# A change to a kernel

A Trainium2 kernel in Tile for eight cores. Each change is traced through the code before it is run; then its result is given, and at the end why.

## The inputs

From the reference program:

~~~python
D_MODEL = 2048
BATCH = 1
SEQ = 256
DEPTH = 1
H_A = 8
KV_A = 2
HPG_A = H_A // KV_A
HD_A = 128
L_CMP = 32
STRIDE_CMP = 16
L_SEL = 64
N_SEL = 8
WIN_A = 512
H_B = 8
KV_B = 2
HPG_B = H_B // KV_B
HD_B = 64
WIN_B = 128
H_C = 4
HD_C = 128
BLK_C = 256
TOPK_C = 3
Q_BLOCK = 128
GATHER_CHUNK = 64
N_GROUPS = 4
EXP_PER_GROUP = 8
N_EXPERTS = N_GROUPS * EXP_PER_GROUP
D_EXPERT = 256
TOPK_EXPERT = 2
LN_EPS = 1e-5
NEG_INF = -1e30
Q_A_W = H_A * HD_A
KV_A_W = 3 * 2 * KV_A * HD_A
GATE_A_W = 3 * H_A
Q_B_W = H_B * HD_B
KV_B_W = KV_B * HD_B
C_W = H_C * HD_C
MERGE_W = 3 * D_MODEL
IN_WIDTHS = (Q_A_W, KV_A_W, GATE_A_W, Q_B_W, KV_B_W, KV_B_W, C_W, C_W, C_W, MERGE_W)
D_IN = sum(IN_WIDTHS)
kernel_name = 'hybrid_nsa_swa_moba_hmoe'
~~~

The reference program's inputs, by name, type and shape, before any split over the cores:

~~~text
x: bfloat16 [1, 256, 2048]
w_in: bfloat16 [1, 2048, 11032]
nsa_cmp_pos: bfloat16 [1, 2, 32, 128]
nsa_cmp_w: bfloat16 [1, 2, 32, 128, 128]
sink_b: bfloat16 [1, 8]
w_br_a: bfloat16 [1, 1024, 2048]
w_br_b: bfloat16 [1, 512, 2048]
w_br_c: bfloat16 [1, 512, 2048]
w_out: bfloat16 [1, 2048, 2048]
ln1_g: bfloat16 [1, 2048]
ln1_b: bfloat16 [1, 2048]
w_group: bfloat16 [1, 2048, 4]
b_group: bfloat16 [1, 4]
w_router: bfloat16 [1, 2048, 32]
b_router: bfloat16 [1, 32]
w_gate: bfloat16 [1, 32, 2048, 256]
w_up: bfloat16 [1, 32, 2048, 256]
w_down: bfloat16 [1, 32, 256, 2048]
ln2_g: bfloat16 [1, 2048]
ln2_b: bfloat16 [1, 2048]
~~~

## The kernel

This version passes the check below. Parts that the changes do not touch are left out, as marked.

~~~python
import contextlib
import numpy as np
import ml_dtypes
from concourse import mybir
import concourse.bass as bass
BF = mybir.dt.bfloat16
F32 = mybir.dt.float32
ACT = mybir.ActivationFunctionType
ALU = mybir.AluOpType
AX = mybir.AxisListType
ds = bass.ds
CORES = ("core_a", "core_b", "hbm")
G8 = [list(range(8))]
ALPHA = 2.0 ** 0.25
EPS = 1e-5
NEG = -1e30
CAP = 64
WBUFS = 12
INF = 4
ENGS = [mybir.EngineType.PE, mybir.EngineType.Activation, mybir.EngineType.DVE, mybir.EngineType.Pool, mybir.EngineType.SP]
def input_shard_spec():
    return {
        "w_br_a": (None, None, CORES),
        "w_br_b": (None, None, CORES),
        "w_br_c": (None, None, CORES),
        "w_out": (None, CORES, None),
        "w_gate": (None, CORES, None, None),
        "w_up": (None, CORES, None, None),
        "w_down": (None, CORES, None, None),
    }
def _const_table():
    i = np.arange(128)
    r, c = i[:, None], i[None, :]
    return np.concatenate([np.eye(128), (r < c % 32) & (r < 32), (r % 32 == c % 32) / 2048.0, r == c // 32], 1).astype(np.float32).astype(ml_dtypes.bfloat16)
def _index_table():
    out = np.zeros((8, 16), np.int32)
    out[:, 0] = [1536, 1792, 2048, 2304, 1024, 1280, 768, 3096]
    out[:, 1] = [2584, 2968, 0, 384, 3352, 3736, 4120, 4504]
    out[:, 2] = [2 + 16, 2 + 16, 2 + 16, 3 + 16, 3 + 16, 3 + 16, 12, 13]
    for pid in range(8):
        for r in range(8):
            m3 = 3 if pid in (2, 3) else 0
            out[pid, 3 + r] = ((pid + r // 2) & (3 - m3)) + (m3 & (r % 3))
    return out
def _scale_table():
# ... lines 46 to 59 left out
def kernel(tc, ins, outs):
    nc = tc.nc
    SYNC = mybir.DependencyInfo(mybir.DependencyClass.Sync, mybir.DependencyReason.DATA)
    cb_d = nc.inline_tensor(_const_table(), name="const_bf_tab")
    tab_d = nc.inline_tensor(_index_table(), name="index_tab")
    sc_d = nc.inline_tensor(_scale_table(), name="scale_tab")
    with contextlib.ExitStack() as es:
        wp = es.enter_context(tc.sbuf_pool(name="wp", bufs=WBUFS))
        one = es.enter_context(tc.sbuf_pool(name="one", bufs=1))
        psp = es.enter_context(tc.psum_pool(name="psp", bufs=8))
        def bank(name, shape, dt=F32):
            return psp.tile(shape, dt, name=name, tag="bank")
        def wtile(name, shape):
            return wp.tile(shape, BF, name=name, tag="w")
# ... lines 74 to 76 left out
        def wload(out, in_, inflight=3):
            if tiny:
                tload(*tiny.pop(0))
            d = nc.sync.dma_start(out=out, in_=in_)
            if len(stream) >= inflight:
                tc.add_manual_dep(d.ins, stream[-inflight].ins.name, SYNC, reason="pace")
            if hold:
                tc.add_manual_dep(d.ins, hold.pop(), SYNC, reason="exchange first")
            stream.append(d)
            return d
        def sload(out, in_):
            nc.scalar.dma_start(out=out, in_=in_)
        def tload(out, in_):
            nc.sync.dma_start(out=out, in_=in_)
        xn = one.tile([128, 2, 2048], BF, name="xn", tag="N")
        xv = ins["x"][0].rearrange("(c p) d -> p c d", p=128)
        cb = one.tile([128, 384], BF, name="cb")
        sload(cb[:, 0:128], cb_d[:, 0:128])
        for c in range(2):
            for hb in range(2):
                sload(xn[:, c, hb * 1024:hb * 1024 + 1024], xv[:, c, hb * 1024:hb * 1024 + 1024])
        idb, tri, blkb = [cb[:, i * 128:i * 128 + 128] for i in range(3)]
        ones = one.tile([128, 128], BF, name="ones")
        nc.gpsimd.memset(ones[:], 0.0)
        nc.gpsimd.memset(ones[0:32], 1.0)
        iot = one.tile([128, CAP, 4], BF, name="iot")
        nc.gpsimd.iota(iot[:], pattern=[[1, CAP], [0, 4]], base=0, channel_multiplier=0, allow_small_or_imprecise_dtypes=True)
        key = one.tile([128, 256], F32, name="key", tag="s3")
        nc.gpsimd.iota(key[:], pattern=[[1, 256]], base=0, channel_multiplier=0, allow_small_or_imprecise_dtypes=True)
        kce = one.tile([128, 15], F32, name="kce")
        nc.gpsimd.iota(kce[:], pattern=[[16, 15]], base=31, channel_multiplier=0, allow_small_or_imprecise_dtypes=True)
        sc = one.tile([128, 12], F32, name="sc")
        class Regs:
            def __init__(self, eng):
                self.pid = eng.partition_id()
                self.made = {}
            def __getattr__(self, k):
                if k not in self.made:
                    sa, pid = nc.s_assert_within, self.pid
                    self.made[k] = {
                        "grp": lambda: sa(pid >> 2, 0, 1),
                        "hlf": lambda: sa(pid >> 1, 0, 3),
                        "par": lambda: sa(pid & 1, 0, 1),
                        "six": lambda: sa((self.hlf + 1) >> 2, 0, 1),
                        "two": lambda: sa((self.hlf + 3) >> 2, 0, 1),
                        "mid": lambda: sa((self.hlf & 1) - self.six, 0, 1),
                        "four": lambda: sa(pid & 3, 0, 3),
                        "third": lambda: sa((pid * 11) >> 5, 0, 2),
                    }[k]()
                return self.made[k]
        def late_sc():
            nc.scalar.dma_start(out=sc[:], in_=sc_d[ds(Regs(nc.scalar).pid, 1), :, :].rearrange("a p f -> p (a f)"))
        rok = sc[:, 5:6]
        def table(eng, pid_, col, lo, hi):
            return eng.value_load(tab_d[ds(pid_, 1), col:col + 1], min_val=lo, max_val=hi)
        rs = Regs(nc.sync)
        pid = rs.pid
        col_a = table(nc.sync, pid, 0, 0, 3096)
        col_b = table(nc.sync, pid, 1, 0, 4504)
        wv = ins["w_in"][0].rearrange("(k p) c -> p k c", p=128)
        wia = wtile("wia", [128, 16, 256])
        for q in range(4):
            wload(wia[:, 4 * q:4 * q + 4], wv[:, 4 * q:4 * q + 4, ds(col_a, 256)], 5)
        lnr = one.tile([4, 4, 512], BF, name="lnr", tag="s7")
        for i, nm in enumerate(("ln1_g", "ln1_b", "ln2_g", "ln2_b")):
            tiny.append((lnr[:, i], ins[nm][0].rearrange("(q f) -> q f", q=4)))
        sel4 = one.tile([4, 128], BF, name="sel4")
        tiny.append((sel4[:], cb_d[0:4, 384:512]))
        snk = one.tile([128, 8], BF, name="snk")
        tiny.append((snk[:], ins["sink_b"][0:1, :].partition_broadcast(128)))
        wib = []
        for q in range(2):
            t = wtile(f"wib{q}", [128, 8, 384])
            for hf in range(2):
                kk = 8 * q + 4 * hf
                wload(t[:, 4 * hf:4 * hf + 4], wv[:, kk:kk + 4, ds(col_b, 384)], INF)
            wib.append(t)
        cw = one.tile([128, 2, 4, 128], BF, name="cw", tag="s4")
        for kv in range(2):
            wload(cw[:, kv], ins["nsa_cmp_w"][0, kv].rearrange("l d e -> d l e")[:, ds(pid * 4, 4), :], INF)
        cp8 = one.tile([8, 128], BF, name="cp8")
        for kv in range(2):
            tiny.append((cp8[kv * 4:kv * 4 + 4, :], ins["nsa_cmp_pos"][0, kv][ds(pid * 4, 4), :]))
        wga = one.tile([128, 16, 24], BF, name="wga")
        wload(wga[:], wv[:, :, 2560:2584], INF)
        def wquarter(t, v, n=16):
            for q in range(0, n, 4):
                wload(t[:, q:q + 4], v[:, q:q + 4], INF)
        wmg = []
        def load_mg(i):
            t = wtile(f"wmg{i}", [128, 16, 256])
            for q in range(0, 16, 4):
                wload(t[:, q:q + 4], wv[:, q:q + 4, ds(4888 + i * 2048 + pid * 256, 256)], INF)
            wmg.append(t)
        load_mg(0)
        rb = one.tile([128, 36], BF, name="rb")
        tiny.append((cb[:, 128:384], cb_d[:, 128:384]))
        tiny.append((rb[:, 0:4], ins["b_group"][0:1, :].partition_broadcast(128)))
        tiny.append((rb[:, 4:36], ins["b_router"][0:1, :].partition_broadcast(128)))
        load_mg(1)
        load_mg(2)
# ... lines 178 to 181 left out
        wbc = one.tile([128, 4, 256], BF, name="wbc")
# ... lines 183 to 187 left out
        cf = one.tile([128, 256], F32, name="cf")
        idf, blk = cf[:, 0:128], cf[:, 128:256]
        wrf = one.tile([128, 8, 2, 32], BF, name="wrf")
        wload(wrf[:], ins["w_router"][0].rearrange("(c p j) e -> p c j e", p=128, j=2), INF)
        wgf = one.tile([128, 8, 2, 4], BF, name="wgf")
        wload(wgf[:], ins["w_group"][0].rearrange("(c p j) e -> p c j e", p=128, j=2), INF)
        wg, wu, wd = [None] * 4, [None] * 4, [None] * 4
        def after(op, n=INF):
            hold.extend([op.ins.name] * n)
        def load_gu(e):
            for nm, lst in (("w_gate", wg), ("w_up", wu)):
                lst[e] = wtile(f"{nm}{e}", [128, 16, 256])
                for q in range(4):
                    pieces.append((lst[e], ins[nm][0, e].rearrange("(k p) c -> p k c", p=128), 4 * q))
        def load_pieces(n):
            for t, v, q in pieces[:n]:
                wload(t[:, q:q + 4], v[:, q:q + 4], INF)
            del pieces[:n]
        pieces = []
        def load_down():
            for e in range(4):
                wd[e] = wtile(f"wdn{e}", [128, 2, 4, 2, 256])
            for h in range(2):
                for e in range(4):
                    v = ins["w_down"][0, e].rearrange("(k p) (q h c) -> p k q h c", p=128, q=4, h=2)
                    for f in range(2):
                        wload(wd[e][:, f, :, h], v[:, f, :, h], INF)
        load_gu(0)
        load_gu(1)
        load_pieces(12)
        late_sc()
        es.enter_context(tc.manual_schedule(engines={mybir.EngineType.PE, mybir.EngineType.Activation,
                                                     mybir.EngineType.DVE, mybir.EngineType.Pool}))
        wrm = one.tile([128, 512], BF, name="wrm", tag="th0")
        nc.vector.memset(wrm[:], 0.0)
        def warm(n, after=None):
            pw_ = bank("pwarm", [128, 512])
            for _ in range(n):
                nc.tensor.matmul(pw_[:], lhsT=wrm[:, 0:128], rhs=wrm[:], start=True, stop=True)
        warm(7)
        rt = Regs(nc.tensor)
        i_qa = table(nc.tensor, rt.pid, 2, 12, 19)
        for k_ in ("grp", "par", "six", "two"):
            getattr(rt, k_)
        xT = one.tile([128, 16, 256], BF, name="xT", tag="X")
        for c in range(2):
            for hb in range(2):
                pt = bank("pxt", [128, 8, 128], BF)
                for j in range(8):
                    k = hb * 8 + j
                    nc.tensor.transpose(pt[:, j, :], xn[:, c, k * 128:(k + 1) * 128], idb)
                dst = xT[:, hb * 8:hb * 8 + 8, c * 128:(c + 1) * 128]
                if hb == 0:
                    nc.vector.tensor_copy(dst, pt[:])
                else:
                    nc.scalar.copy(dst, pt[:])
        bias = one.tile([128, 926], BF, name="bias", tag="s6")
        b_n0, b_n1 = bias[:, 0:128], bias[:, 128:384]
        b_c = [bias[:, 384:399], bias[:, 399:414]]
        b_b1, b_cc = bias[:, 414:670], bias[:, 670:926]
        dist = one.tile([128, 256], F32, name="dist", tag="sg0")
        far = one.tile([128, 256], F32, name="far", tag="sg1")
        def alibi(out, keys, n, t, slope):
            d = dist[:, 0:n]
            nc.vector.tensor_scalar(d, keys, sc[:, t:t + 1], sc[:, slope:slope + 1], op0=ALU.subtract, op1=ALU.mult)
            nc.vector.scalar_tensor_tensor(out, d, NEG, d, op0=ALU.mult, op1=ALU.min)
        def biases():
            alibi(b_n0, key[:, 0:128], 128, 8, 6)
            alibi(b_n1, key[:], 256, 9, 6)
            for i in range(2):
                alibi(b_c[i], kce[:], 15, 8 + i, 6)
            alibi(b_cc, key[:], 256, 10, 7)
            nc.vector.tensor_scalar(far[:], key[:], sc[:, 8:9], NEG, op0=ALU.is_le, op1=ALU.mult)
            nc.vector.tensor_tensor(b_b1, b_n1, far[:], op=ALU.add)
        zs = one.tile([128, 6, 256], BF, name="zs", tag="s5")
        nc.gpsimd.memset(zs[:, 5:6], 0.0)
        zb = one.tile([128, 8, 256], BF, name="zb", tag="zb")
        rv, ra, rp = Regs(nc.vector), Regs(nc.scalar), Regs(nc.gpsimd)
        selx = one.tile([128, 4, 128], BF, name="selx", tag="th1")
        nc.gpsimd.memset(selx[:], 0.0)
        for q in range(4):
            nc.gpsimd.tensor_copy(selx[:, q, 32 * q:32 * q + 32], idb[:, ds(rp.four * 32, 32)])
        om = one.tile([128, 640], BF, name="om")
        nc.gpsimd.memset(om[64:128, 384:640], 0.0)
        onef = one.tile([128, 128], F32, name="onef")
        nc.gpsimd.memset(onef[:], 1.0)
        mhalf = one.tile([128, 1], F32, name="mhalf")
        nc.gpsimd.memset(mhalf[:], -0.5)
        zr = one.tile([128, 24, 256], BF, name="zr", tag="Z")
        zra, zrb = zr[:, 0:16].rearrange("p (r a) t -> p r a t", a=2), zr[:, 16:24]
        cva = one.tile([128, 8, 62], F32, name="cva", tag="s8")
        tg = one.tile([128, 3, 2, 256], BF, name="tg")
        gate_work = [(i, m, q) for i in range(3) for q in range(2) for m in range(2)]
        pgs = {}
        def merge_gates(n):
            for _ in range(n):
                i, m, q = gate_work.pop(0)
                if q == 0:
                    pgs[i, m] = bank("pg", [128, 256])
                for k in range(8 * q, 8 * q + 8):
                    nc.tensor.matmul(pgs[i, m][:], lhsT=wmg[i][:, k, m * 128:(m + 1) * 128], rhs=xT[:, k, :],
                                     start=(k == 0), stop=(k == 15))
                if q == 1:
                    nc.scalar.activation(tg[:, i, m], pgs[i, m][:], ACT.Tanh, scale=0.5)
        def zdyn(b, t0=0, n=256):
            tt = slice(t0, t0 + n) if isinstance(t0, int) else ds(t0, n)
            return zr[:, ds(b, 1), tt].rearrange("p a t -> p (a t)")
        nmx = one.tile([128, 9], F32, name="nmx")
        sm = one.tile([128, 9], F32, name="sm")
        rr = one.tile([128, 9], F32, name="rr")
        widths = [15, 128, 128, 15, 256, 256, 128, 256, 256]
        pb = [one.tile([128, w], BF, name=f"pb{u}") for u, w in enumerate(widths)]
        def pu(u):
            return pb[u][:]
        def logits(ps, b, q, k):
            nc.tensor.matmul(ps, lhsT=idb, rhs=b, start=True, stop=False)
            nc.tensor.matmul(ps, lhsT=q, rhs=k, start=False, stop=True)
        def softmax(u, src):
            nc.scalar.activation(pu(u), src, ACT.Exp, bias=nmx[:, u:u + 1], accum_out=sm[:, u:u + 1])
        def finish(us, gate=None, step=1):
            sl = slice(us[0], us[-1] + 1, step)
            nc.vector.reciprocal(rr[:, sl], sm[:, sl])
            if gate is not None:
                nc.vector.tensor_tensor(rr[:, sl], rr[:, sl], gate, op=ALU.mult)
            for u in us:
                eng = nc.gpsimd if u == 7 else nc.vector
                eng.tensor_scalar(pu(u), pu(u), rr[:, u:u + 1], None, op0=ALU.mult)
        def negmax(sl, src):
            nc.vector.tensor_reduce(nmx[:, sl], src, axis=AX.X, op=ALU.max, negate=True)
        pT = one.tile([128, 11, 128], BF, name="pT", tag="s2")
        tu = [(4, 0), (4, 1), (5, 0), (5, 1), (1, 0), (2, 0), (8, 0), (8, 1), (6, 0), (7, 0), (7, 1)]
        idx = {ub: n for n, ub in enumerate(tu)}
        def transposes(lo, hi, eng):
            pt = bank("ptr", [128, hi - lo, 128], BF)
            for n in range(lo, hi):
                u, kk = tu[n]
                nc.tensor.transpose(pt[:, n - lo, :], pu(u)[:, kk * 128:(kk + 1) * 128], idb)
            eng(pT[:, lo:hi], pt[:])
        with tc.collective(replica_groups=G8, shared_outs=[zr[:], cva[:]], sems=3) as cc:
            pza = [bank(f"pza{j}", [128, 256]) for j in range(2)]
            for k, j in [(k, j) for k in range(12) for j in range(2)] + [(k, j) for j in range(2) for k in range(12, 16)]:
                nc.tensor.matmul(pza[j][:], lhsT=wia[:, k, j * 128:(j + 1) * 128], rhs=xT[:, k, :],
                                 start=(k == 0), stop=(k == 15))
            nc.scalar.mul(zs[:, 0], pza[0][:], sc[:, 0:1])
            nc.vector.tensor_scalar(zs[:, 1], pza[1][:], sc[:, 1:2], None, op0=ALU.mult)
            inc = cc.remote_dma_broadcast_einops(zra, zs[:, 0:2], remote_sem=cc.sems[0], repeat="R p a f -> S p R a f")
            zbsel = []
            zeng = [nc.vector, nc.scalar, nc.gpsimd] * 3
            for r in range(8):
                zbsel.append(table(zeng[r], (rv, ra, rp)[r % 3].pid, 3 + r, 0, 3))
            biases()
            nc.gpsimd.tensor_copy(idf, idb)
            nc.gpsimd.tensor_copy(blk, blkb)
            pzb = [bank(f"pzb{j}", [128, 1, 256]) for j in range(3)]
            for k, j in [(k, j) for k in range(12) for j in range(3)] + [(k, j) for j in range(3) for k in range(12, 16)]:
                nc.tensor.matmul(pzb[j][:, 0, :], lhsT=wib[k // 8][:, k % 8, j * 128:(j + 1) * 128],
                                 rhs=xT[:, k, :], start=(k == 0), stop=(k == 15))
            nc.vector.tensor_scalar(zs[:, 2], pzb[0][:, 0], sc[:, 2:3], None, op0=ALU.mult)
            nc.scalar.mul(zs[:, 3], pzb[1][:, 0], sc[:, 3:4])
            nc.vector.tensor_scalar(zs[:, 4], pzb[2][:, 0], sc[:, 4:5], None, op0=ALU.mult)
            for r in range(8):
                src = zs[:, ds(zbsel[r] + 2, 1), :].rearrange("p a t -> p (a t)")
                (zeng[r].copy if zeng[r] is nc.scalar else zeng[r].tensor_copy)(zb[:, r, :], src)
            inc2 = cc.remote_dma_broadcast_einops(zrb, zb[:], remote_sem=cc.sems[1], rearrange="R p S f -> S p R f")
            lnq = one.tile([128, 4, 512], BF, name="lnq", tag="s8b")
            plns = [bank("pln", [128, 512]) for _ in range(4)]
            for i in range(4):
                nc.tensor.matmul(plns[i][:], lhsT=sel4[:], rhs=lnr[:, i], start=True, stop=True)
            pxo = bank("pxo", [128, 512])
            own = xn[:, ds(rt.grp, 1), :].rearrange("p a c -> p (a c)")
            for q in range(4):
                nc.tensor.matmul(pxo[:], lhsT=selx[:, q], rhs=own[:, q * 512:q * 512 + 512], start=(q == 0), stop=(q == 3))
            pcp = bank("pcp", [128, 8], BF)
            nc.tensor.transpose(pcp[:], cp8[:], idb[0:8, 0:8])
            cpT = one.tile([128, 8], BF, name="cpT")
            nc.scalar.copy(cpT[:], pcp[:])
            cc.wait_inc(cc.sems[0], inc, acquire=[zr[:, 0:16]])
            pcv = bank("pcv", [128, 2, 31])
            for kv in range(2):
                for lq in range(4):
                    nc.tensor.matmul(pcv[:, kv, 0:30], lhsT=cw[:, kv, lq, :],
                                     rhs=zr[:, 8 + 2 * kv:10 + 2 * kv, ds(rt.pid * 4 + lq, 15, step=16)],
                                     start=(lq == 0), stop=(lq == 3))
                for lq in range(4):
                    nc.tensor.matmul(pcv[:, kv, 30:31], lhsT=cw[:, kv, lq, :], rhs=cpT[:, kv * 4 + lq:kv * 4 + lq + 1],
                                     start=(lq == 0), stop=(lq == 3))
            cvs = one.tile([128, 62], F32, name="cvs")
            nc.vector.tensor_copy(cvs[:], pcv[:].rearrange("p a b -> p (a b)"))
            inc3 = cc.remote_dma_broadcast_einops(cva[:], cvs[:], remote_sem=cc.sems[2], repeat="R p f -> S p R f")
            vn = one.tile([128, 4, 2, 128], BF, name="vn", tag="s3")
            pvt = bank("pvt", [128, 2, 2, 128], BF)
            for i, b in ((0, rt.grp + 2), (1, rt.grp + 6)):
                for kk in range(2):
                    nc.tensor.transpose(pvt[:, i, kk, :], zdyn(b, kk * 128, 128), idb)
            nc.scalar.copy(vn[:, 0:2], pvt[:, 0:2])
            pvb = bank("pvb", [128, 2, 64])
            for kk in range(2):
                nc.tensor.matmul(pvb[:, kk, :], lhsT=zr[:, 15, kk * 128:(kk + 1) * 128], rhs=cb[:, ds(rt.grp * 64, 64)], start=True, stop=True)
            nc.scalar.copy(vn[:, 3, :, 0:64], pvb[:])
            pqb = bank("pqb", [64, 256])
            nc.tensor.matmul(pqb[:], lhsT=cb[:, ds(rt.grp * 64, 64)], rhs=zr[:, 14, :], start=True, stop=True)
            kbt = one.tile([64, 256], BF, name="kbt")
            nc.scalar.copy(kbt[:], pqb[:])
            xres = one.tile([128, 2, 256], F32, name="xres", tag="s1")
            nc.scalar.mul(xres[:].rearrange("p h f -> p (h f)"), pxo[:], ALPHA)
            for i in range(4):
                (nc.vector.tensor_copy if i < 3 else nc.scalar.copy)(lnq[:, i], plns[i][:])
            pga = bank("pga", [128, 2, 24])
            for c in range(2):
                for k in range(16):
                    nc.tensor.matmul(pga[:, c, :], lhsT=xT[:, k, c * 128:(c + 1) * 128], rhs=wga[:, k, :],
                                     start=(k == 0), stop=(k == 15))
            ga = one.tile([128, 2, 24], F32, name="ga")
            nc.scalar.activation(ga[:], pga[:], ACT.Tanh, scale=0.5)
            gs = one.tile([128, 2, 3], F32, name="gs")
            nc.vector.tensor_scalar(gs[:], ga[:, :, ds(rv.pid * 3, 3)], 0.5, 0.5, op0=ALU.mult, op1=ALU.add)
            nc.vector.tensor_tensor(gs[:, 0, 0:1], gs[:, 0, 0:1], rok, op=ALU.mult)
            skf = one.tile([128, 2], F32, name="skf")
            nc.vector.tensor_scalar(skf[:, 0:1], snk[:, ds(rv.pid, 1)], 1.0, None, op0=ALU.mult)
            nc.vector.tensor_scalar(skf[:, 1:2], skf[:, 0:1], -1.0, None, op0=ALU.mult)
            pgb = bank("pgb", [128, 2, 4, 128], BF)
            for i in range(2):
                lv = lnq[:, i].rearrange("p (h f j) -> p h j f", h=2, j=2)
                for h in range(2):
                    for j in range(2):
                        nc.tensor.transpose(pgb[:, i, 2 * h + j, :], lv[:, h, j], idb)
            gbf = one.tile([128, 2, 4, 4], F32, name="gbf")
# ... lines 415 to 417 left out
            q0, q1 = zdyn(i_qa, 0, 128), zdyn(i_qa, 128, 128)
            k0, k1 = zdyn(rt.grp), zdyn(rt.grp + 4)
            s1 = bank("s1", [128, 2, 256])
            logits(s1[:, 0, :], b_n1, q1, k0)
            logits(s1[:, 1, :], b_n1, q1, k1)
            negmax(slice(4, 6), s1[:])
            s0 = bank("s0", [128, 2, 128])
            logits(s0[:, 0, :], b_n0, q0, zdyn(rt.grp, 0, 128))
            logits(s0[:, 1, :], b_n0, q0, zdyn(rt.grp + 4, 0, 128))
            pqq = bank("pqq", [64, 256])
            nc.tensor.matmul(pqq[:], lhsT=cb[:, ds(rt.par * 64, 64)], rhs=zdyn(rt.six + 16), start=True, stop=True)
            softmax(4, s1[:, 0, :])
            softmax(5, s1[:, 1, :])
            negmax(slice(1, 3), s0[:])
            softmax(1, s0[:, 0, :])
            softmax(2, s0[:, 1, :])
            qb = one.tile([64, 256], BF, name="qb")
            nc.vector.tensor_copy(qb[:], pqq[:])
            s3 = bank("s3", [128, 256])
            logits(s3[:], b_cc, zdyn(rt.six + 20, nc.s_assert_within(rt.par * 128, 0, 128), 128), zdyn(rt.grp + 21))
            merge_gates(2)
            s2 = bank("s2", [128, 384])
# ... lines 440 to 442 left out
        cvr = one.tile([128, 2, 31], F32, name="cvr")
        nc.vector.tensor_reduce(cvr[:].rearrange("p a b -> p (a b)"), cva[:].rearrange("p r f -> p f r"), axis=AX.X, op=ALU.add)
        kvcT = one.tile([128, 2, 15], BF, name="kvcT")
        for kv in range(2):
            nc.vector.tensor_scalar(kvcT[:, kv, :], cvr[:, kv, ds(rv.grp * 15, 15)], cvr[:, kv, 30:31], None, op0=ALU.add)
        finish((4, 5), gs[:, 1, 1:3])
        s4 = bank("s4", [128, 2, 16])
        logits(s4[:, 0, 0:15], b_c[0], q0, kvcT[:, 0, :])
        logits(s4[:, 1, 0:15], b_c[1], q1, kvcT[:, 0, :])
        negmax(slice(0, 4, 3), s4[:, :, 0:15])
        softmax(0, s4[:, 0, 0:15])
# ... lines 454 to 456 left out
        vcn = one.tile([15, 128], BF, name="vcn")
# ... lines 458 to 468 left out
        pcT = one.tile([15, 2, 128], BF, name="pcT")
# ... lines 470 to 475 left out
        esk = one.tile([128, 2], F32, name="esk")
        nc.scalar.activation(esk[:], nmx[:, 6:8], ACT.Exp, bias=skf[:, 0:1])
        pvt2 = bank("pvt2", [128, 2, 128], BF)
        for kk in range(2):
            nc.tensor.transpose(pvt2[:, kk, :], zdyn(rt.two + 22, kk * 128, 128), idb)
        merge_gates(1)
        po = bank("po", [128, 256])
        for c in range(2):
            mm = []
            for br, u in ((0, 1 + 3 * c), (1, 2 + 3 * c)):
                for kk in range(c + 1):
                    mm.append((vn[:, br, kk, :], pT[:, idx[(u, kk)], :]))
            mm.append((vcn[:], pcT[:, c, :]))
            for n, (l, r) in enumerate(mm):
                nc.tensor.matmul(po[:, c * 128:(c + 1) * 128], lhsT=l, rhs=r, start=(n == 0), stop=(n == len(mm) - 1))
        nc.vector.tensor_copy(om[:, 0:256], po[:])
        nc.vector.tensor_tensor(sm[:, 6:8], sm[:, 6:8], esk[:], op=ALU.add)
        finish((6, 7, 8))
        nc.scalar.copy(vn[:, 2], pvt2[:])
        merge_gates(1)
        transposes(6, 11, nc.vector.tensor_copy)
        oall = one.tile([128, 8, 640], BF, name="oall", tag="R1")
        with tc.collective(replica_groups=G8, shared_outs=[oall[:]], sems=2) as cc:
            inc2 = cc.remote_dma_broadcast_einops(oall[:, :, 0:256], om[:, 0:256], remote_sem=cc.sems[1], repeat="R p f -> S p R f")
            merge_gates(1)
            poc = bank("poc", [128, 128])
            for kk in range(2):
                nc.tensor.matmul(poc[:], lhsT=vn[:, 2, kk, :], rhs=pT[:, idx[(8, kk)], :], start=(kk == 0), stop=(kk == 1))
            nc.vector.tensor_copy(om[:, 256:384], poc[:])
            pob = bank("pob", [64, 256])
            nc.tensor.matmul(pob[:, 0:128], lhsT=vn[:, 3, 0, 0:64], rhs=pT[:, idx[(6, 0)], :], start=True, stop=True)
            for kk in range(2):
                nc.tensor.matmul(pob[:, 128:256], lhsT=vn[:, 3, kk, 0:64], rhs=pT[:, idx[(7, kk)], :], start=(kk == 0), stop=(kk == 1))
            nc.scalar.copy(om[0:64, 384:640], pob[:])
            inc = cc.remote_dma_broadcast_einops(oall[:, :, 256:640], om[:, 256:640], remote_sem=cc.sems[0], repeat="R p f -> S p R f")
            merge_gates(len(gate_work))
            gw = one.tile([128, 16, 36], F32, name="gw")
            cpr = one.tile([128, 2, 36], F32, name="cpr")
            bw = one.tile([128, 16, 36], F32, name="bw", tag="s2")
            cc.wait_inc(cc.sems[1], inc2, acquire=[oall[:, :, 0:256]])
            cc.wait_inc(cc.sems[0], inc, acquire=[oall[:, :, 256:640]])
        mg = one.tile([128, 2, 256], BF, name="mg")
        for m in range(2):
            cs = slice(m * 128, (m + 1) * 128)
            mu = one.tile([128, 3, 256], F32, name=f"mu{m}", tag=("mu", "zb")[m])
            for br in (0, 2, 1):
                pbr = bank("pbr", [128, 256])
                if br == 0:
                    mm = [(wba[:, h, cs], oall[:, h, 0:256]) for h in range(8)]
                elif br == 1:
                    mm = [(wbb[:, h, cs], oall[0:64, h, 384:640]) for h in range(8)]
                else:
                    mm = [(wbc[:, j, cs], oall[:, 2 * j:2 * j + 2, 256:384]) for j in range(4)]
                for n, (l, r) in enumerate(mm):
                    nc.tensor.matmul(pbr[:], lhsT=l, rhs=r, start=(n == 0), stop=(n == len(mm) - 1))
                nc.vector.scalar_tensor_tensor(mu[:, br], tg[:, br, m], 1.0, pbr[:], op0=ALU.add, op1=ALU.mult)
                if br == 2:
                    nc.gpsimd.tensor_tensor(mu[:, 0], mu[:, 0], mu[:, 2], op=ALU.add)
            nc.vector.tensor_tensor(mg[:, m], mu[:, 0], mu[:, 1], op=ALU.add)
        for i, t in ((0, gw), (1, bw)):
            gb_ = gbf[:, i].rearrange("p q a -> p (q a)").unsqueeze(2)
            nc.gpsimd.tensor_tensor(t[:, :, 0:4], wgf[:].rearrange("p c j e -> p (c j) e"), gb_.to_broadcast([128, 16, 4]), op=ALU.mult)
            nc.gpsimd.tensor_tensor(t[:, :, 4:36], wrf[:].rearrange("p c j e -> p (c j) e"), gb_.to_broadcast([128, 16, 32]), op=ALU.mult)
        def partial_half(nm, ysrc, h, lhs, rhs, early=False, add=False):
            pps_ = [bank(nm, [128, 2, 256]) for _ in range(4)]
            def mms(s2_, a, m):
                for q in range(4):
                    nc.tensor.matmul(pps_[s2_][32 * q:32 * q + 32, a], lhsT=lhs(m, 2 * s2_ + a), rhs=rhs(m, q, h),
                                     start=(m == 0), stop=(m == 1))
# ... lines 545 to 561 left out
        def send_half(cc, ysrc, ydst, h):
            return cc.remote_dma_broadcast_einops(ydst[:, h], ysrc[:, h], remote_sem=cc.sems[h], rearrange="R p S f -> S p R f")
        sq = one.tile([128, 256], F32, name="sq")
        def sum_half(nm, ydst, h):
            pys = bank(nm + "s", [128, 256])
            for r in range(8):
                nc.tensor.matmul(pys[:], lhsT=idb, rhs=ydst[:, h, r], start=(r == 0), stop=(r == 7))
            return pys
        def moment_half(pst, st, h):
            nc.tensor.matmul(pst[:], lhsT=blk, rhs=st[:, h], start=(h == 0), stop=(h == 1))
        def moments(nm, pst):
            nmean = one.tile([128, 1], F32, name=nm + "nmean")
            nc.vector.tensor_scalar(nmean[:], pst[:, 0:1], -1.0, None, op0=ALU.mult)
            var = one.tile([128, 1], F32, name=nm + "var")
            nc.vector.scalar_tensor_tensor(var[:], nmean[:], pst[:, 0:1], pst[:, 1:2], op0=ALU.mult, op1=ALU.add)
            nc.vector.tensor_scalar(var[:], var[:], 0.0, EPS, op0=ALU.max, op1=ALU.add)
            rstd = one.tile([128, 1], F32, name=nm + "rstd")
            nc.gpsimd.tensor_tensor(rstd[:], var[:], mhalf[:], op=ALU.pow)
            return nmean[:], rstd
        y1 = one.tile([128, 2, 8, 256], BF, name="y1", tag="N")
        ya1 = one.tile([128, 2, 8, 256], BF, name="ya1", tag="R2")
        with tc.collective(replica_groups=G8, shared_outs=[ya1[:]], sems=2) as cc:
            incs = []
            for h in range(2):
                last = partial_half("pw", y1, h, lambda m, s_: mg[:, m, 32 * s_:32 * s_ + 32],
                             lambda m, q, h: wo[:, m, q * 512 + h * 256:q * 512 + h * 256 + 256], h == 0)
                incs.append(send_half(cc, y1, ya1, h))
            after(last)
            load_gu(2)
            load_gu(3)
            load_pieces(8)
            for i, t in ((0, gw), (1, bw)):
                nc.vector.tensor_reduce(cpr[:, i], t[:].rearrange("p c e -> p e c"), axis=AX.X, op=ALU.add)
            warm(6)
            pcs = bank("pcs", [128, 72])
            nc.tensor.matmul(pcs[:], lhsT=onef[:], rhs=cpr[:].rearrange("p a b -> p (a b)"), start=True, stop=True)
            csum = one.tile([128, 36], F32, name="csum")
            nc.vector.tensor_scalar(csum[:], pcs[:, 0:36], 1.0 / 2048, None, op0=ALU.mult)
            crow = one.tile([128, 36], F32, name="crow")
            nc.vector.tensor_tensor(crow[:], pcs[:, 36:72], rb[:], op=ALU.add)
            for h in range(2):
                cc.wait_inc(cc.sems[h], incs[h], acquire=[ya1[:, h]])
        z1 = one.tile([128, 2, 256], F32, name="z1", tag="s3")
        zg = one.tile([128, 2, 256], F32, name="zg", tag="s5")
        zT = one.tile([128, 2, 2, 128], F32, name="zT", tag="s2")
        st1 = one.tile([128, 2, 2], F32, name="st1")
        plg = bank("plg", [128, 36])
        def z_half(h, pys):
            nc.vector.scalar_tensor_tensor(z1[:, h], pys[:], 0.5, xres[:, h], op0=ALU.mult, op1=ALU.add,
                                           accum_out=st1[:, h, 0:1])
            nc.scalar.activation(sq[:], z1[:, h], ACT.Square, accum_out=st1[:, h, 1:2])
            nc.gpsimd.tensor_tensor(zg[:, h], z1[:, h], lnq[:, 0, h * 256:(h + 1) * 256], op=ALU.mult)
        def zt_half(h):
            pzt = bank("pzt", [128, 2, 128])
            zv = z1[:, h].rearrange("p (f j) -> p j f", j=2)
            for j in range(2):
                nc.tensor.transpose(pzt[:, j, :], zv[:, j], idf)
            nc.vector.tensor_copy(zT[:, h], pzt[:])
        def logit_half(h):
            for j in range(2):
                for q in range(4):
                    nc.tensor.matmul(plg[32 * q:32 * q + 32, :], lhsT=zT[:, h, j, 32 * q:32 * q + 32], rhs=gw[:, 4 * q + 2 * h + j, :],
                                     start=(h == 0 and j == 0), stop=(h == 1 and j == 1))
        z_half(0, sum_half("l1", ya1, 0))
        warm(2)
        zt_half(0)
        pys = sum_half("l1", ya1, 1)
# ... lines 629 to 636 left out
        slg = one.tile([128, 36], F32, name="slg")
# ... lines 638 to 640 left out
        def bc(ap, n):
            return ap.unsqueeze(len(ap.shape)).to_broadcast(list(ap.shape) + [n])
        def small(nm, w, dt=F32):
            return one.tile([128, w], dt, name=nm)
        x1b = one.tile([128, 2, 256], BF, name="x1b", tag="x1b")
        t1 = one.tile([128, 2, 256], F32, name="t1", tag="s4")
        xall = one.tile([128, 2, 8, 256], BF, name="xall", tag="R1")
        cwr = one.tile([128, 8, 32], BF, name="cwr")
        x1f = one.tile([128, 2, 256], F32, name="x1f", tag="s1")
        with tc.collective(replica_groups=G8, shared_outs=[xall[:], cwr[:]], sems=3) as cc:
            incs = []
            def centre(h, gain, zg_, t_, nm_, eng=nc.vector):
                eng.scalar_tensor_tensor(t_[:, h], gain[:, h * 256:h * 256 + 256], nm_, zg_[:, h], op0=ALU.mult, op1=ALU.add)
            def shift(eng, h, t_, bias_, rstd_, out_):
                return eng.scalar_tensor_tensor(out_[:, h], t_[:, h], rstd_[:], bias_[:, h * 256:h * 256 + 256], op0=ALU.mult, op1=ALU.add)
            def send_x(h):
                incs.append(cc.remote_dma_broadcast_einops(xall[:, h], x1b[:, h], remote_sem=cc.sems[h], repeat="R p f -> S p R f"))
            centre(0, lnq[:, 0], zg, t1, nmean)
            centre(1, lnq[:, 0], zg, t1, nmean)
# ... lines 660 to 700 left out
            cc.wait_inc(cc.sems[2], inc3, acquire=[cwr[:]])
        warm(20)
        sel = one.tile([128, 8, 4], BF, name="sel")
        nc.vector.tensor_scalar(sel[:], cwr[:, :, ds(rv.pid * 4, 4)], 0.0, None, op0=ALU.is_gt)
        pps = bank("pps", [128, 8, 4])
        nc.tensor.matmul(pps[:], lhsT=tri, rhs=sel[:], start=True, stop=False)
        for s_ in range(7):
            nc.tensor.matmul(pps[:, s_ + 1:], lhsT=ones, rhs=sel[:, s_:s_ + 1].to_broadcast([128, 7 - s_, 4]), start=False, stop=(s_ == 6))
        pos = one.tile([128, 8, 4], F32, name="pos")
        nc.vector.tensor_scalar(pos[:], sel[:], -4096.0, 4096.0, op0=ALU.mult, op1=ALU.add)
        posb = one.tile([128, 8, 4], BF, name="posb")
        nc.vector.tensor_tensor(posb[:], pos[:], pps[:], op=ALU.add)
        cw4 = one.tile([128, 8, 4], BF, name="cw4")
        nc.vector.tensor_copy(cw4[:], cwr[:, :, ds(rv.pid * 4, 4)])
        iot4 = iot[:]
        def slots(posb_):
            gt = one.tile([128, 8, CAP, 4], BF, name="gt", tag="s7")
            for hf in range(2):
                ss = slice(4 * hf, 4 * hf + 4)
                nc.vector.tensor_tensor(gt[:, ss], iot4.unsqueeze(1).to_broadcast([128, 4, CAP, 4]),
                                        posb_[:, ss].unsqueeze(2).to_broadcast([128, 4, CAP, 4]), op=ALU.is_equal)
            gwt = one.tile([32, 8, 4, CAP], BF, name="gwt", tag="zb")
            nc.gpsimd.tensor_tensor(gwt[:].rearrange("p s e c -> p s c e"), gt[0:32],
                                    cw4[0:32].unsqueeze(2).to_broadcast([32, 8, CAP, 4]), op=ALU.mult)
            return gt, gwt
        def gather(gt):
            xg = one.tile([128, 16, 4 * CAP], BF, name="xg", tag="X")
# ... lines 728 to 746 left out
        most = one.tile([128, 1], F32, name="most")
        nc.vector.tensor_reduce(most[:], pct[:], axis=AX.X, op=ALU.max)
        mosti = one.tile([128, 1], mybir.dt.int32, name="mosti")
        nc.vector.tensor_copy(mosti[:], most[:])
        warm(3)
        xg = gather(gt)
        yg = one.tile([128, 2, 2, 4, 256], BF, name="yg", tag="N")
        aT = one.tile([128, 2, 2, 2 * CAP], BF, name="aT")
        korder = [4 * q + 2 * h + j for h in range(2) for q in range(4) for j in range(2)]
        def gate_up(pr, mid=None):
# ... lines 757 to 765 left out
            th = one.tile([128, 256], F32, name=f"th{pr}", tag=f"th{pr}")
            nc.scalar.activation(th[:], pgu[0][:], ACT.Tanh, scale=0.5)
            sg = one.tile([128, 256], F32, name=f"sg{pr}", tag=f"sg{pr}")
            nc.vector.scalar_tensor_tensor(sg[:], th[:], 1.0, pgu[0][:], op0=ALU.add, op1=ALU.mult)
            a_ = one.tile([128, 256], BF, name=f"a{pr}")
            nc.vector.tensor_tensor(a_[:], sg[:], pgu[1][:], op=ALU.mult)
            return a_
        def act_t(pr, a_):
            pat = bank("pat", [128, 2, 128], BF)
            for f in range(2):
                nc.tensor.transpose(pat[:, f], a_[:, f * 128:f * 128 + 128], idb)
            nc.vector.tensor_copy(aT[:, pr], pat[:])
# ... lines 778 to 793 left out
        def slots_t(gwt, tag=None):
            pgT = bank("pgT", [128, 2, 8, 32], BF)
            for pr in range(2):
                for s_ in range(8):
                    nc.tensor.transpose(pgT[:, pr, s_, :], gwt[:, s_, 2 * pr:2 * pr + 2, :].rearrange("p e s -> p (e s)"), idb[0:32, 0:32])
            gT = one.tile([128, 2, 8, 32], BF, name="gT", tag=tag or "gT")
            nc.scalar.copy(gT[:], pgT[:])
            return gT
# ... lines 802 to 804 left out
        y2 = one.tile([128, 2, 8, 256], BF, name="y2", tag="Z")
        ya2 = one.tile([128, 2, 8, 256], BF, name="ya2", tag="R2")
        def scatter(h):
            partial_half("pyc", y2, h, lambda pr, s_: gT[:, pr, s_, :], lambda pr, q, h: yg[:, pr, h, q])
        def overflow(hs):
            with tc.If(nmost > CAP):
                ov = one.tile([128, 4096], BF, name="ov", tag="X")
# ... lines 812 to 820 left out
                acc = one.tile([CAP, 2, 256], F32, name="acc", tag="s3")
                rgm = one.tile([128, 4], F32, name="rgm", tag="ga")
# ... lines 823 to 826 left out
                xc = one.tile([128, 8, 128], BF, name="xc", tag="zb")
                tho = one.tile([CAP, 2, 256], F32, name="tho", tag="s5")
                for p in range(256 // CAP - 1):
                    nc.vector.tensor_scalar(posx[:, :, 4 * p:4 * p + 4], posb[:], -float(CAP * (p + 1)), None, op0=ALU.add)
                with tc.For_i(0, nc.s_assert_within(((nmost + (CAP - 1)) >> 6) * 4 - 4, 0, npx)) as n:
                    e = nc.s_assert_within(n & 3, 0, 3)
                    nc.vector.tensor_tensor(gto, iot4[:, :, 0].unsqueeze(1).to_broadcast([128, 8, CAP]),
                                            posx[:, :, ds(n, 1)].to_broadcast([128, 8, CAP]), op=ALU.is_equal)
                    for s_ in range(8):
                        nc.vector.tensor_tensor(gtm[:, s_], gto[:, s_].unsqueeze(1).to_broadcast([128, 4, CAP]),
                                                rgm[:].unsqueeze(2).to_broadcast([128, 4, CAP]), op=ALU.mult)
                    nc.vector.tensor_tensor(gwo, gto[0:32], cw4[0:32, :, ds(e, 1)].to_broadcast([32, 8, CAP]), op=ALU.mult)
                    nc.vector.memset(acc[:], 0.0)
                    with tc.For_i(0, 4) as hj:
                        hh, jj = nc.s_assert_within(hj >> 1, 0, 1), nc.s_assert_within(hj & 1, 0, 1)
                        nc.vector.tensor_copy(xc[:], xall[:, ds(hh, 1), :, ds(jj * 128, 128)].rearrange("p a s f -> p (a s) f"))
                        px = bank("px", [128, 4, CAP])
                        for s_ in range(8):
                            nc.tensor.matmul(px[:], lhsT=xc[:, s_], rhs=gtm[:, s_], start=(s_ == 0), stop=(s_ == 7))
                        nc.vector.tensor_copy(xgo, px[:])
                        for g, nm in enumerate(("w_gate", "w_up")):
                            src = ins[nm][0, ds(e, 1)].rearrange("a (q r) c -> r (a q) c", q=4)
                            nc.sync.dma_start(out=wgu[:, g], in_=src[ds(hj * 128, 128)])
                        pgu = bank("pgu", [CAP, 2, 256])
                        for q in range(4):
# ... lines 852 to 861 left out
                    for q in range(4):
                        src = ins["w_down"][0, ds(e, 1)].rearrange("a (f r) c -> r (a f) c", f=2)
                        nc.sync.dma_start(out=wdo[:], in_=src[:, :, q * 512:q * 512 + 512])
                        for f in range(2):
                            nc.tensor.matmul(pdo[:], lhsT=aTo[:, f], rhs=wdo[:, f], start=(f == 0), stop=(f == 1))
                        nc.scalar.copy(yx[:, q], pdo[:])
                    with tc.For_i(0, 8) as s_:
                        pgo = bank("pgo", [CAP, 32], BF)
                        nc.tensor.transpose(pgo[:], gwo[:, ds(s_, 1)].rearrange("p a c -> p (a c)"), idb[0:32, 0:32])
                        nc.scalar.copy(gTo, pgo[:])
                        pso = bank("pso", [128, 2, 256])
                        for q in range(4):
                            nc.tensor.matmul(pso[32 * q:32 * q + 32], lhsT=gTo, rhs=yx[:, q], start=True, stop=True)
                        dst = y2[:, hs, ds(s_, 1)].rearrange("p h a f -> p h (a f)")
                        nc.vector.tensor_tensor(dst, dst, pso[:, hs], op=ALU.add)
        with tc.collective(replica_groups=G8, shared_outs=[ya2[:]], sems=2) as cc:
# ... lines 878 to 892 left out
        z2 = one.tile([128, 2, 256], F32, name="z2", tag="s3")
        z2g = one.tile([128, 2, 256], F32, name="z2g", tag="s5")
        st2 = one.tile([128, 2, 2], F32, name="st2")
        for h in range(2):
            pys = pys0 if h == 0 else sum_half("l2", ya2, 1)
            nc.vector.scalar_tensor_tensor(z2[:, h], x1f[:, h], ALPHA, pys[:], op0=ALU.mult, op1=ALU.add, accum_out=st2[:, h, 0:1])
            nc.scalar.activation(sq[:], z2[:, h], ACT.Square, accum_out=st2[:, h, 1:2])
            nc.gpsimd.tensor_tensor(z2g[:, h], z2[:, h], lnq[:, 2, h * 256:(h + 1) * 256], op=ALU.mult)
            if h == 0:
                pst2 = bank("l2p", [128, 2])
            moment_half(pst2, st2, h)
        nmean2, rstd2 = moments("l2", pst2)
        ob = one.tile([128, 2, 256], BF, name="ob", tag="x1b")
        t2 = one.tile([128, 2, 256], F32, name="t2", tag="s4")
        oa = one.tile([128, 2, 8, 256], BF, name="oa", tag="R1")
        with tc.collective(replica_groups=G8, shared_outs=[oa[:]], sems=2) as cc:
# ... lines 909 to 911 left out
            for h in range(2):
                nc.vector.scalar_tensor_tensor(ob[:, h], t2[:, h], rstd2[:], lnq[:, 3, h * 256:h * 256 + 256], op0=ALU.mult, op1=ALU.add)
                incs.append(cc.remote_dma_broadcast_einops(oa[:, h], ob[:, h], remote_sem=cc.sems[h], repeat="R p f -> S p R f"))
            for h in range(2):
                cc.wait_inc(cc.sems[h], incs[h], acquire=[oa[:, h]])
# ... lines 917 to 922 left out
~~~

## The check

Each version is built for the chip and then run in the instruction-level simulator with its race detector on. The run must end, and the outputs must be finite and agree with the reference within bounds. A version can fail by a data race, a semaphore race, a deadlock, NaN or inf, wrong values, a read of memory that it has not written, or a refusal by the build. The simulator fills memory that was never written with NaN and refuses most reads of bytes that still belong to an earlier tile. Tile gives a tile its slot at its first write; tiles of one tag take their slots in the order in which the code first writes them, while other ready work may be reordered; a deadlock over slots is found when the kernel is built.

## Change 1, to the kernel above

~~~diff
--- before.py
+++ after.py
@@ -124,8 +124,6 @@
                         "third": lambda: sa((pid * 11) >> 5, 0, 2),
                     }[k]()
                 return self.made[k]
-        def late_sc():
-            nc.scalar.dma_start(out=sc[:], in_=sc_d[ds(Regs(nc.scalar).pid, 1), :, :].rearrange("a p f -> p (a f)"))
         rok = sc[:, 5:6]
         def table(eng, pid_, col, lo, hi):
             return eng.value_load(tab_d[ds(pid_, 1), col:col + 1], min_val=lo, max_val=hi)
@@ -215,7 +213,6 @@
         load_gu(0)
         load_gu(1)
         load_pieces(12)
-        late_sc()
         es.enter_context(tc.manual_schedule(engines={mybir.EngineType.PE, mybir.EngineType.Activation,
                                                      mybir.EngineType.DVE, mybir.EngineType.Pool}))
         wrm = one.tile([128, 512], BF, name="wrm", tag="th0")
@@ -224,6 +221,12 @@
             pw_ = bank("pwarm", [128, 512])
             for _ in range(n):
                 nc.tensor.matmul(pw_[:], lhsT=wrm[:, 0:128], rhs=wrm[:], start=True, stop=True)
+        rv, ra, rp = Regs(nc.vector), Regs(nc.scalar), Regs(nc.gpsimd)
+        nc.scalar.dma_start(out=sc[:], in_=sc_d[ds(ra.pid, 1), :, :].rearrange("a p f -> p (a f)"))
+        zbsel = []
+        zeng = [nc.vector, nc.scalar, nc.gpsimd] * 3
+        for r in range(8):
+            zbsel.append(table(zeng[r], (rv, ra, rp)[r % 3].pid, 3 + r, 0, 3))
         warm(7)
         rt = Regs(nc.tensor)
         i_qa = table(nc.tensor, rt.pid, 2, 12, 19)
@@ -254,15 +257,13 @@
         def biases():
             alibi(b_n0, key[:, 0:128], 128, 8, 6)
             alibi(b_n1, key[:], 256, 9, 6)
-            for i in range(2):
-                alibi(b_c[i], kce[:], 15, 8 + i, 6)
             alibi(b_cc, key[:], 256, 10, 7)
             nc.vector.tensor_scalar(far[:], key[:], sc[:, 8:9], NEG, op0=ALU.is_le, op1=ALU.mult)
             nc.vector.tensor_tensor(b_b1, b_n1, far[:], op=ALU.add)
+        biases()
         zs = one.tile([128, 6, 256], BF, name="zs", tag="s5")
         nc.gpsimd.memset(zs[:, 5:6], 0.0)
         zb = one.tile([128, 8, 256], BF, name="zb", tag="zb")
-        rv, ra, rp = Regs(nc.vector), Regs(nc.scalar), Regs(nc.gpsimd)
         selx = one.tile([128, 4, 128], BF, name="selx", tag="th1")
         nc.gpsimd.memset(selx[:], 0.0)
         for q in range(4):
@@ -331,11 +332,8 @@
             nc.scalar.mul(zs[:, 0], pza[0][:], sc[:, 0:1])
             nc.vector.tensor_scalar(zs[:, 1], pza[1][:], sc[:, 1:2], None, op0=ALU.mult)
             inc = cc.remote_dma_broadcast_einops(zra, zs[:, 0:2], remote_sem=cc.sems[0], repeat="R p a f -> S p R a f")
-            zbsel = []
-            zeng = [nc.vector, nc.scalar, nc.gpsimd] * 3
-            for r in range(8):
-                zbsel.append(table(zeng[r], (rv, ra, rp)[r % 3].pid, 3 + r, 0, 3))
-            biases()
+            for i in range(2):
+                alibi(b_c[i], kce[:], 15, 8 + i, 6)
             nc.gpsimd.tensor_copy(idf, idb)
             nc.gpsimd.tensor_copy(blk, blkb)
             pzb = [bank(f"pzb{j}", [128, 1, 256]) for j in range(3)]
@@ -353,10 +351,7 @@
             plns = [bank("pln", [128, 512]) for _ in range(4)]
             for i in range(4):
                 nc.tensor.matmul(plns[i][:], lhsT=sel4[:], rhs=lnr[:, i], start=True, stop=True)
-            pxo = bank("pxo", [128, 512])
-            own = xn[:, ds(rt.grp, 1), :].rearrange("p a c -> p (a c)")
-            for q in range(4):
-                nc.tensor.matmul(pxo[:], lhsT=selx[:, q], rhs=own[:, q * 512:q * 512 + 512], start=(q == 0), stop=(q == 3))
+            warm(2)
             pcp = bank("pcp", [128, 8], BF)
             nc.tensor.transpose(pcp[:], cp8[:], idb[0:8, 0:8])
             cpT = one.tile([128, 8], BF, name="cpT")
@@ -388,8 +383,6 @@
             nc.tensor.matmul(pqb[:], lhsT=cb[:, ds(rt.grp * 64, 64)], rhs=zr[:, 14, :], start=True, stop=True)
             kbt = one.tile([64, 256], BF, name="kbt")
             nc.scalar.copy(kbt[:], pqb[:])
-            xres = one.tile([128, 2, 256], F32, name="xres", tag="s1")
-            nc.scalar.mul(xres[:].rearrange("p h f -> p (h f)"), pxo[:], ALPHA)
             for i in range(4):
                 (nc.vector.tensor_copy if i < 3 else nc.scalar.copy)(lnq[:, i], plns[i][:])
             pga = bank("pga", [128, 2, 24])
@@ -509,6 +502,12 @@
             nc.scalar.copy(om[0:64, 384:640], pob[:])
             inc = cc.remote_dma_broadcast_einops(oall[:, :, 256:640], om[:, 256:640], remote_sem=cc.sems[0], repeat="R p f -> S p R f")
             merge_gates(len(gate_work))
+            pxo = bank("pxo", [128, 512])
+            own = xn[:, ds(rt.grp, 1), :].rearrange("p a c -> p (a c)")
+            for q in range(4):
+                nc.tensor.matmul(pxo[:], lhsT=selx[:, q], rhs=own[:, q * 512:q * 512 + 512], start=(q == 0), stop=(q == 3))
+            xres = one.tile([128, 2, 256], F32, name="xres", tag="s1")
+            nc.scalar.mul(xres[:].rearrange("p h f -> p (h f)"), pxo[:], ALPHA)
             gw = one.tile([128, 16, 36], F32, name="gw")
             cpr = one.tile([128, 2, 36], F32, name="cpr")
             bw = one.tile([128, 16, 36], F32, name="bw", tag="s2")
~~~

### Trace

1. The hunks in order.
 - a) `late_sc` is deleted, both definition and call.
 - b) After `def warm`, `rv, ra, rp`, the `sc` DMA on the scalar queue and the eight `zbsel` table loads now stand ahead of `warm(7)`, inside the manual schedule.
 - c) `biases()` loses its two `b_c` calls and is called right after its definition. It touches `bias` (tag s6), `dist` (sg0), `far` (sg1), `key` (s3) and `sc`. The old `rv, ra, rp` line goes.
 - d) In the first collective, the table loads and `biases()` give way to two `alibi(b_c[i], ...)` calls.
 - e) The `pxo` matmuls there give way to `warm(2)`, which uses one PSUM tile of tag bank.
 - f) The `xres` write (tag s1) leaves the first collective.
 - g) `pxo`, `own` and `xres` reappear in the second collective after `merge_gates(len(gate_work))`.

2. Does every reader of `sc` still follow a write? The only printed writer is `nc.scalar.dma_start(out=sc[:], in_=sc_d[ds(ra.pid, 1), ...])`. It covers all 12 columns, and it is traced before `warm(7)`. The first reader is now `alibi(b_n0, key[:, 0:128], 128, 8, 6)`, which uses `sc[:, 8:9]` and `sc[:, 6:7]`. It is traced later, on Vector. `rok = sc[:, 5:6]` is only a view, first used at `gs`. The semaphores are generated from tile accesses, so Vector waits for the DMA's full count. The body of `_scale_table` is left out, but its row shape is unchanged. The write comes before every read.

3. Can the new place of that DMA make a cycle? On the Activation queue the order is: DMA issue, value loads for r = 1, 4, 7, then `nc.scalar.copy(dst, pt[:])` for the hb = 1 banks. The DMA reads only DRAM and a register from `ra.pid`, and it writes a slot that no earlier tile held. It therefore waits for no compute engine. The x loads (`sload(xn...)`) were traced earlier. Vector reaches `biases()` after its two hb = 0 copies of `xT` and then waits for `sc`. Activation issued that DMA before any instruction that waits for Tensor. No edge leads back from the DMA to Vector.

4. Are the names defined in time? `ra` is bound on the line just above its use in the DMA, and `rp` before `rp.four` in `selx`. `rv` serves `zbsel`, `gs`, `skf` and the later code. `Regs` and `table` are defined above. In `zbsel`, r = 0 takes nc.vector with rv, r = 1 nc.scalar with ra, r = 2 nc.gpsimd with rp, and r = 7 nc.scalar with ra. `zeng` has nine entries and `(rv, ra, rp)[r % 3]` keeps the engines matched. The columns are 3 to 10 of 16, with range 0 to 3, as in `_index_table`. The copies that use `zbsel[r] + 2` come after `zs` is written, and the same engine holds the register.

5. Do the longer-lived registers overrun anything? Vector and Activation hold three values each and Pool two, over a stretch that also contains `rp.four` on Pool. The removed `Regs(nc.scalar)` in `late_sc` drops one partition-id read on Activation. The Trainium skill does not give a register count. The printed lines add no new value, but a longer life for eight spread over three engines, and nothing in them shows an overrun.

6. `bias` is written in pieces. Which pieces, and when? Early: columns 0:128, 128:384, 670:926 and 414:670 (`b_b1`, from `b_n1` and `far`). Later: 384:399 and 399:414, from `alibi(b_c[i], kce[:], 15, 8 + i, 6)`. The union is still 0 to 926. In `tensor_tensor(b_b1, b_n1, far[:])`, `b_n1` is written two calls earlier. `b_c` is first read at `logits(s4[:, 0, 0:15], b_c[0], ...)`, after the first collective closes. Columns 8 and 9 of `sc` match the old `8 + i`. Nothing is left unwritten.

7. `dist` is shared scratch. Does the order of calls matter? Each `alibi` writes `dist[:, 0:n]` and then reads the same n in the next Vector instruction: 128, 256, 256, then later 15 and 15. All these slices start at column 0 and so overlap, so the read waits for its write and the next write waits for the read. `far` is written and read once. The tags sg0 and sg1 pass next to `sg0`/`sg1` in `gate_up`, long after, so first-write order in those tags is the same.

8. Is `key` alive at the early call, and does its slot free for `vn`? `key` is filled by a Pool iota before the manual schedule. Its last reader is now the `far` line, earlier than before. `vn` (s3) is first written by `nc.scalar.copy(vn[:, 0:2], pvt[:, 0:2])` in the first collective. Its wait is for Vector instructions that precede even `zs[:, 1]`. That release comes sooner than in the old order.

9. What banks are open around `warm(2)`? `plns` takes four and stays open until the `lnq` copies. `pwarm` takes one, replacing `pxo` in the count. It has no reader other than Tensor itself, whereas `pxo` stayed until the Activation `mul`. Then come `pcp`, `pcv`, `pvt`, `pvb` and `pqb`. At `pcv` the open set is 4 + `pwarm` + `pcp` + `pcv` = 7 at worst, and `pwarm` frees when its two matmuls finish. Formerly the `mul` released `pxo` only after `kbt`, so pressure falls by one bank. `wrm` (th0) was memset before `warm(7)`, and its successor `th0` comes in `gate_up`, so its bytes are still its own. Each warm matmul is 512 fp32, one bank, with start and stop set.

10. Do the moved `pxo` matmuls still read live data? `xn` (tag N) is fully loaded by four scalar DMAs: 2 c by 2 hb by 1024 columns. The next tile in tag N is `y1`, first written inside `partial_half` in the collective after the second one. `selx` (th1) is written on Pool and its successor is `th1` in `gate_up`. `own` is sliced q·512 for q = 0, 1, 2, 3, ending at 2048, as wide as `xn[:, c, :]`. Start falls on q = 0 and stop on q = 3, one group in its own bank. `rt.grp` was forced ahead by the `getattr` loop. The reads stay ahead of reuse.

11. Could Tensor block at `pxo` in the second collective, waiting for a bank? Before it, `poc` is read by Vector (`om[:, 256:384]`), `pob` by Activation, and the remaining `pg` banks by Activation's tanh, which sits ahead of `nc.scalar.mul(xres...)`. None of those readers waits for `pxo`. The following `pbr` banks are read by Vector against `tg`, written earlier on Activation. There is no backward edge.

12. `xres` (s1) next to `x1f` (s1): is first-write order kept? `xres` is first written in the second collective and read by `z_half`. `x1f` is declared after the third collective, after `z_half` is traced. So `xres` still comes first among the printed users. Whether a left-out line uses s1 in between cannot be told. The `mul` itself is Activation reading one fp32 PSUM bank and writing fp32 SBUF, 512 values into [128, 512], a legal form.

13. Do the collectives lose a wait? In the first, `inc`, `inc2` and `inc3` and the printed `wait_inc` on `sems[0]` are unchanged, and neither `pxo` nor `xres` is in `shared_outs`. In the second, the added lines sit after both broadcasts are issued and before `cc.wait_inc(cc.sems[1], ...)`. They touch neither `oall` nor `om`, so no increment or wait changes its partner.

14. Weighing. No step ended in a fault. The riskiest new access is the late read of `xn` and `selx` by `pxo`, which closes because `y1` (tag N) and `th1` are first written later in the code. Next is the early `biases()` read of `sc`, closed by the DMA traced before it, which waits for no compute engine. What remains is left-out lines using tag s1, and the register lifetime. The forecast is that the version passes with unchanged values.

Verdict before the run: it passes the check (chance of passing: 88 in 100).

### Result

The version passed the check.

## Why change 1 passed

A near version deadlocked:

~~~text
concourse.bass_interp.DeadlockException: Deadlock detected!
Tile y1_955 (needed by I-991, InstTensorCopy from kernel.py::553) is waiting for a slot of tag 'N' of pool 'one' (bufs=1); all of that tag's slots are held by xn_103.
Tile pxo_1119 (needed by I-1120, InstMatmult from kernel.py::591) is waiting for a slot of tag 'bank' of pool 'psp' (bufs=8); all of that tag's slots are held by pw_1032, pw_1033, pw_1034, pw_1035, pw_959, pw_960, pw_961, pw_962.
If the tiles on a line above must be live at the same time, raise bufs= for their tag or give some of them another tag.
[cut]
~~~

From that version to this one:

~~~diff
--- before.py
+++ after.py
@@ -503,4 +503,10 @@
             inc = cc.remote_dma_broadcast_einops(oall[:, :, 256:640], om[:, 256:640], remote_sem=cc.sems[0], repeat="R p f -> S p R f")
             merge_gates(len(gate_work))
+            pxo = bank("pxo", [128, 512])
+            own = xn[:, ds(rt.grp, 1), :].rearrange("p a c -> p (a c)")
+            for q in range(4):
+                nc.tensor.matmul(pxo[:], lhsT=selx[:, q], rhs=own[:, q * 512:q * 512 + 512], start=(q == 0), stop=(q == 3))
+            xres = one.tile([128, 2, 256], F32, name="xres", tag="s1")
+            nc.scalar.mul(xres[:].rearrange("p h f -> p (h f)"), pxo[:], ALPHA)
             gw = one.tile([128, 16, 36], F32, name="gw")
             cpr = one.tile([128, 2, 36], F32, name="cpr")
@@ -586,11 +592,5 @@
             for i, t in ((0, gw), (1, bw)):
                 nc.vector.tensor_reduce(cpr[:, i], t[:].rearrange("p c e -> p e c"), axis=AX.X, op=ALU.add)
-            pxo = bank("pxo", [128, 512])
-            own = xn[:, ds(rt.grp, 1), :].rearrange("p a c -> p (a c)")
-            for q in range(4):
-                nc.tensor.matmul(pxo[:], lhsT=selx[:, q], rhs=own[:, q * 512:q * 512 + 512], start=(q == 0), stop=(q == 3))
-            xres = one.tile([128, 2, 256], F32, name="xres", tag="s1")
-            nc.scalar.mul(xres[:].rearrange("p h f -> p (h f)"), pxo[:], ALPHA)
-            warm(2)
+            warm(6)
             pcs = bank("pcs", [128, 72])
             nc.tensor.matmul(pcs[:], lhsT=onef[:], rhs=cpr[:].rearrange("p a b -> p (a b)"), start=True, stop=True)
~~~

The moved `pxo` matmuls read `xn`, which holds the only slot of tag N in pool `one` (bufs=1). The easiest break is reading `xn` after the next tile of that tag, `y1`, has been first written. In the passing version the four matmuls stand after `merge_gates(len(gate_work))` in the second collective. `y1` is declared later and first written in the collective after it, through `partial_half("pw", y1, ...)`. So the last read of `xn` comes before the first write of `y1` in code order, and the slot can be released.

In the near version the same block stood after the `partial_half` calls, beside the `tensor_reduce` into `cpr`. The message shows the cycle: `y1_955`, needed by the copy I-991, waits for tag 'N', held by `xn_103`. `pxo_1119`, needed by the matmul I-1120, waits for tag 'bank', all eight slots held by `pw_...` tiles. Those two sets, `pw_959` to `pw_962` and `pw_1032` to `pw_1035`, match the four banks that `partial_half` takes per half. Their evacuation into `y1` cannot start until `xn` is released, and that needs `pxo`. That tag 'N' has one slot, still held by `xn` when `y1` needs it, comes from the message; that a tile takes its slot at its first write comes from the check's text.

On a chip. No chip run of this version is shown, and a pass in the simulator leaves that open.

The trace in hindsight. The forecast was right. Step 10 decided it: the `pxo` reads of `xn` precede the first write of `y1` in tag N. Step 11 added that no bank wait runs backward.

Two steps hold a false sentence. Step 9 says "At `pcv` the open set is 4 + `pwarm` + `pcp` + `pcv` = 7 at worst". The tag has eight slots and `pzb0` to `pzb2` precede these tiles, so 7 is a count of the tiles named, not a worst case; tiles still awaiting evacuation are left out. The conclusion that pressure does not rise there holds. The same step names Tensor as a reader of `pwarm`; Tensor only writes that bank, and nothing reads it. Step 6 says `b_n1` is written "two calls earlier"; `alibi(b_cc, ...)` and the `far` call stand between, so it is three calls earlier, and the order it argues from is still right.

Steps 2 and 12 touched left-out lines. The pass settles step 5's register doubt for the build, and step 12's doubt over tag s1.

To carry over. When a late reader of a tile in a bufs=1 tag is moved, check that its last read stands in the code before the first write of the tag's next tile, and whether that write's banks are what the reader needs.
